# A change to a kernel

A Trainium2 kernel in raw Bass. Each change is traced through the code before it is run; then its result is given, and at the end why.

## The inputs

From the reference program:

~~~python
D_MODEL = 2048
BATCH = 1
SEQ = 512
DEPTH = 1
EXPAND = 2
D_MIX = EXPAND * D_MODEL
W_CONV = D_MIX // 2
W_ATTN = D_MIX - W_CONV
HEAD_DIM = 128
N_HEADS = W_ATTN // HEAD_DIM
CONV_WIDTH = 31
Q_BLOCK = 128
LN_EPS = 1e-5
DN_ALPHA = (2.0 * DEPTH) ** 0.25
DN_BETA = (8.0 * DEPTH) ** -0.25
SPLIT_SIZES = (
    W_CONV,
    W_CONV,
    W_CONV,
    W_ATTN,
    W_ATTN,
    W_ATTN,
    N_HEADS,
    W_ATTN,
)
D_IN = sum(SPLIT_SIZES)
kernel_name = "hybrid_conformer_conv_fox_attn_deepnorm"
_drawn_inputs = setup_inputs
def setup_inputs(seed: int = 0) -> dict:
    key = jax.random.key(seed)
    ks = jax.random.split(key, 12)
    x = jax.random.normal(ks[0], (BATCH, SEQ, D_MODEL), jnp.float32)
    w_in = jax.random.normal(ks[1], (D_MODEL, D_IN), jnp.float32) * D_MODEL ** -0.5
    b_small = 0.02 * jax.random.normal(ks[2], (D_IN,), jnp.float32)
    b_forget = 2.0 + 2.0 * jax.random.uniform(ks[3], (N_HEADS,), jnp.float32)
    f_off = sum(SPLIT_SIZES[:6])
    b_in = b_small.at[f_off:f_off + N_HEADS].set(b_forget)
    w_dw = jax.random.normal(ks[4], (CONV_WIDTH, W_CONV), jnp.float32) * CONV_WIDTH ** -0.5
    b_dw = 0.02 * jax.random.normal(ks[5], (W_CONV,), jnp.float32)
    g_conv_norm = 1.0 + 0.05 * jax.random.normal(ks[6], (W_CONV,), jnp.float32)
    b_conv_norm = 0.02 * jax.random.normal(ks[7], (W_CONV,), jnp.float32)
    w_out = jax.random.normal(ks[8], (D_MIX, D_MODEL), jnp.float32) * (D_MIX ** -0.5) * DN_BETA
    b_out = 0.02 * jax.random.normal(ks[9], (D_MODEL,), jnp.float32)
    g_post = 1.0 + 0.05 * jax.random.normal(ks[10], (D_MODEL,), jnp.float32)
    b_post = 0.02 * jax.random.normal(ks[11], (D_MODEL,), jnp.float32)
    return {"x": x, "w_in": w_in, "b_in": b_in, "w_dw": w_dw, "b_dw": b_dw,
            "g_conv_norm": g_conv_norm, "b_conv_norm": b_conv_norm,
            "w_out": w_out, "b_out": b_out, "g_post": g_post, "b_post": b_post}
def setup_inputs(seed=0):
    import zlib
    import numpy as np
    out = dict(_drawn_inputs(seed))
    spreads = {}
    factors = {'b_dw': 8.0, 'g_conv_norm': 7.41, 'b_conv_norm': 28.145, 'b_out': 3.336, 'b_post': 2.912}
    for name, (base, spread) in spreads.items():
        noise = np.random.default_rng([zlib.crc32(name.encode()), seed]).standard_normal(out[name].shape)
        drawn = base * np.exp(spread * noise) if base else spread * noise
        out[name] = __import__('jax').numpy.asarray(drawn.astype(out[name].dtype))
    for name, factor in factors.items():
        out[name] = (out[name] * factor).astype(out[name].dtype)
    return out
~~~

## The kernel

This version passes the check below. Parts that the changes do not touch are left out, as marked.

~~~python
import math
from contextlib import ExitStack
import concourse.bass as bass
from concourse import mybir
F32 = mybir.dt.float32
F32R = mybir.dt.float32r
BF16 = mybir.dt.bfloat16
ACT = mybir.ActivationFunctionType
ALU = mybir.AluOpType
AX = mybir.AxisListType
P = 128
SEQ = 512
D = 2048
KT = D // P
HALF = KT // 2
NT = SEQ // P
HEADS = D // P
TAPS = 31
PAD = TAPS - 1
LN_EPS = 1e-5
ALPHA = 2.0 ** 0.25
SCALE = 1.0 / math.sqrt(P)
MASKED = -1e37
PER_HEAD = 6
T_BODY = 1
T_GATE = T_BODY + PER_HEAD * HEADS
T_OUT = T_GATE + HEADS
OUT_PAIRS = HEADS
N_OUT = 2 * OUT_PAIRS
FIN = 8
SLOTS = 4
VAL, GLU, GATE_C, Q, K, V, GATE_A = range(7)
F_COL = 6 * D
BODY_KINDS = (Q, K, V, GATE_A, VAL, GLU)
BODY_TAPS = (7, 7, 7, 6, 5, 0)
B_DW, G_CN, B_CN = range(3)
NOW = {Q: (0, False), K: (1, False), V: (2, False), GATE_A: (3, True), VAL: (4, True), GLU: (5, True)}
PT_N = [SEQ - P * j for j in range(NT)]
PT_AT = [sum(PT_N[:j]) for j in range(NT + 1)]
PR_AT = [P * i * (i + 1) // 2 for i in range(NT + 1)]
def col_of(kind, i):
    return (F_COL + HEADS if kind == GATE_A else kind * D) + P * i
def build(nc, x, w_in, b_in, w_dw, b_dw, g_cn, b_cn, w_out, b_out, g_post, b_post, out, scratch):
    ctx = ExitStack()
    with ctx:
        def sb(name, shape, dt=F32, where=ctx):
            return where.enter_context(nc.sbuf_tensor(name, shape, dt))
        def sem(name):
            return ctx.enter_context(nc.semaphore(name))
        y = sb("y", [P, 2 * HEADS, SEQ])
        y_flat = y[:, :, :].rearrange("p a b -> p (a b)")
        raw = sb("raw", [P, 2, HALF * P])
        wh = sb("wh", [P, SLOTS, HALF * P], F32R)
        wl = sb("wl", [P, SLOTS, HALF * P], F32R)
        u = sb("u", [P, PAD + SEQ])
        tmp = sb("tmp", [P, SEQ])
        odd = sb("odd", [P, SEQ])
        csum = sb("csum", [P, SEQ])
        ident = sb("ident", [P, P])
        ident16 = sb("ident16", [P, P], BF16)
        mask16 = sb("mask16", [P, P], BF16)
        mean_w = sb("mean_w", [P, P])
        cols = sb("cols", [P, 7 * HEADS])
        hcols = sb("hcols", [P, 7 * HEADS])
        cn = sb("cn", [P, 3 * HEADS])
        hcn = sb("hcn", [P, 3 * HEADS])
        taps = sb("taps", [P, HEADS, TAPS])
        now = sb("now", [P, 6])
# ... lines 69 to 73 left out
        neg_max = sb("neg_max", [P, NT])
        row_sum = sb("row_sum", [P, NT])
        row_inv = sb("row_inv", [P, NT])
        stats = sb("stats", [P, NT, 4, 6])
        mv = sb("mv", [P, 2])
        var_eps = sb("var_eps", [P, 1])
        std = sb("std", [P, 1])
        rs = sb("rs", [P, 1])
        newton = sb("newton", [P, 1])
        first = ExitStack()
        parts = sb("parts", [P, 2 * PT_AT[NT]], F32R, first)
        v_t = sb("v_t", [P, SEQ], F32, first)
        vh = sb("vh", [P, NT * P], F32R, first)
        vl = sb("vl", [P, NT * P], F32R, first)
        probs = sb("probs", [P, PR_AT[NT]], F32, first)
        cum_q = sb("cum_q", [P, SEQ], F32R, first)
        cum_k = sb("cum_k", [P, SEQ], F32R, first)
        first.close()
        zbuf = sb("zbuf", [P, 4, SEQ])
        yh = sb("yh", [P, 2, SEQ], F32R)
        yl = sb("yl", [P, 2, SEQ], F32R)
        sq = sb("sq", [P, 3, SEQ])
        sq_odd = sb("sq_odd", [P, SEQ])
        rstd = sb("rstd", [P, SEQ])
        second = ExitStack()
        xh = sb("xh", [P, KT, SEQ], F32R, second)
        xl = sb("xl", [P, KT, SEQ], F32R, second)
        second.close()
        res = sb("res", [P, NT, D])
        bout_b = sb("bout_b", [P, D])
        gpost_b = sb("gpost_b", [P, D])
        bpost_b = sb("bpost_b", [P, D])
        yh_end = sb("yh_end", [P, 2, SEQ], F32R)
        yl_end = sb("yl_end", [P, 2, SEQ], F32R)
        ps = ctx.enter_context(nc.psum_tensor("ps", [P, 8, SEQ], F32))
        S0, V_BANK, O_BANK = 2, 6, 7
        qh, ql, kh, kl = (parts[:, SEQ * n:SEQ * (n + 1)] for n in range(4))
        pth, ptl = parts[:, 0:PT_AT[NT]], parts[:, PT_AT[NT]:]
        x_rows = y_flat[:, 0:NT * D].rearrange("p (t d) -> p t d", t=NT)
        rows = y_flat[:, NT * D:]
        cum4 = y_flat[0:HEADS, 12 * SEQ:16 * SEQ]
        fz, fa = probs[0:HEADS, 0:SEQ], probs[0:HEADS, SEQ:2 * SEQ]
        fm, fcum = v_t[0:HEADS, :], tmp[0:HEADS, :]
        x_loaded = [sem(f"x_loaded{c}") for c in range(4)]
        rows_loaded, bcast_loaded, stored = sem("rows_loaded"), sem("bcast_loaded"), sem("stored")
        raw_full = [sem("raw_full0"), sem("raw_full1")]
        cum_stored, cum_loaded = sem("cum_stored"), sem("cum_loaded")
        res_loaded = sem("res_loaded")
        const_done, vec_const = sem("const_done"), sem("vec_const")
        xt_turned, xh_done, xl_done = sem("xt_turned"), sem("xh_done"), sem("xl_done")
        cols_turned, cols_done = sem("cols_turned"), sem("cols_done")
        high_done, low_done, half_done = sem("high_done"), sem("low_done"), sem("half_done")
        f_act, f_vec = sem("f_act"), sem("f_vec")
        qk_high, qk_low = sem("qk_high"), sem("qk_low")
        vt_done, v_turned, vh_done, vl_done = sem("vt_done"), sem("v_turned"), sem("vh_done"), sem("vl_done")
        scores_done, max_done, negmax_done = sem("scores_done"), sem("max_done"), sem("negmax_done")
        exp_done, inv_done, probs_done = sem("exp_done"), sem("inv_done"), sem("probs_done")
        p_turned, pth_done, ptl_done, pv_done = sem("p_turned"), sem("pth_done"), sem("ptl_done"), sem("pv_done")
        now_done, nowz_done, nown_done = sem("now_done"), sem("nowz_done"), sem("nown_done")
        gate_read, gate_done, attn_done = sem("gate_read"), sem("gate_done"), sem("attn_done")
# ... lines 134 to 139 left out
        yh_done, yl_done = sem("yh_done"), sem("yl_done")
        res_scaled, res_ready, evac_done = sem("res_scaled"), sem("res_ready"), sem("evac_done")
        fin_vec, fin_act, row_done = sem("fin_vec"), sem("fin_act"), sem("row_done")
        sum_done = sem("sum_done")
        stats_done, scaled_done = sem("stats_done"), sem("scaled_done")
        block = ctx.enter_context(nc.Block())
        def ds(i, n):
            return bass.ds(i, n)
        @block.sync
        def _(sp):
            def load_in(t, col, second_first=False):
                for h in (1, 0) if second_first else (0, 1):
                    if not (second_first and h == 0):
                        sp.wait_ge(low_done, 2 * t + h - 1)
                    src = w_in[D // 2 * h:D // 2 * (h + 1), ds(col, P)]
                    sp.dma_start(raw[:, h, :].rearrange("p (k c) -> p k c", k=HALF),
                                 src.rearrange("(k p) c -> p k c", p=P)).then_inc(raw_full[h], 16)
            def load_out(t, row, half_cols):
                for h in range(2):
                    sp.wait_ge(low_done, 2 * t + h - 1)
                    sp.dma_start(raw[:, h, :], w_out[ds(row + P * h, P), half_cols * 1024:half_cols * 1024 + 1024]) \
                      .then_inc(raw_full[h], 16)
            def load_cum(h):
                sp.dma_start(cum_q[0:2, :].bitcast(F32),
                             scratch[ds(h, 1), 0:2 * SEQ].rearrange("a (r n) -> (a r) n", r=2)).then_inc(cum_loaded, 16)
                sp.dma_start(cum_k[2:4, :].bitcast(F32),
                             scratch[ds(h, 1), 2 * SEQ:4 * SEQ].rearrange("a (r n) -> (a r) n", r=2)).then_inc(cum_loaded, 16)
            def load_first(h):
                src = w_in[D // 2 * h:D // 2 * (h + 1), F_COL:F_COL + P]
                sp.dma_start(raw[:, h, :].rearrange("p (k c) -> p k c", k=HALF),
                             src.rearrange("(k p) c -> p k c", p=P)).then_inc(raw_full[h], 16)
            x_v = x.rearrange("a (t p) d -> p (a t) d", p=P)
            for c in range(4):
# ... lines 173 to 186 left out
            def body(i):
                for s, kind in enumerate(BODY_KINDS):
                    t = i * PER_HEAD + (T_BODY + s)
                    if s + 1 < PER_HEAD:
                        load_in(t + 1, col_of(BODY_KINDS[s + 1], 0) + i * P, BODY_KINDS[s + 1] == VAL)
                    if s == 1 and isinstance(i, int):
                        sp.wait_ge(f_vec, 7)
                        sp.dma_start(scratch, cum4).then_inc(cum_stored, 16)
                        sp.wait_ge(cum_stored, 16)
                        sp.wait_ge(const_done, 8)
                        load_cum(0)
            def next_cum(i):
                sp.wait_ge(scores_done, i * NT + NT)
                load_cum(i + 1)
# ... lines 201 to 225 left out
        def _(pool):
            nc.gpsimd.memset(ident[:, :], 0.0).then_inc(const_done, 1)
            nc.gpsimd.memset(ident16[:, :], 0.0).then_inc(const_done, 1)
            nc.gpsimd.memset(mask16[:, :], 0.0).then_inc(const_done, 1)
            pool.wait_ge(const_done, 3)
            nc.gpsimd.affine_select(out=ident[:, :], in_=ident[:, :], compare_op=ALU.not_equal, fill=1.0,
                                    base=0, pattern=[[-1, P]], channel_multiplier=1).then_inc(const_done, 1)
            nc.gpsimd.affine_select(out=ident16[:, :], in_=ident16[:, :], compare_op=ALU.not_equal, fill=1.0,
                                    base=0, pattern=[[-1, P]], channel_multiplier=1).then_inc(const_done, 1)
            nc.gpsimd.affine_select(out=mask16[:, :], in_=mask16[:, :], compare_op=ALU.is_ge, fill=MASKED,
                                    base=0, pattern=[[-1, P]], channel_multiplier=1).then_inc(const_done, 1)
            pool.wait_ge(vec_const, 4)
            nc.gpsimd.memset(cum_q[0:4, :].bitcast(F32), 1.0).then_inc(const_done, 1)
            nc.gpsimd.memset(cum_k[0:4, :].bitcast(F32), 1.0).then_inc(const_done, 1)
            pool.wait_ge(vec_const, 6)
            pool.wait_ge(conv_done, 1)
            nc.gpsimd.tensor_tensor(csum[:, :], csum[:, :], y[:, HEADS, :], ALU.add).then_inc(csum_done, 1)
            with nc.gpsimd.Fori(1, HEADS) as i:
                pool.wait_ge(conv_done, i + 1)
                pool.wait_ge(csum_done, i)
                nc.gpsimd.tensor_tensor(csum[:, :], csum[:, :], y[:, ds(HEADS + i, 1), :].rearrange("p a b -> p (a b)"),
                                        ALU.add).then_inc(csum_done, 1)
            pool.wait_ge(mean_done, 1)
            nc.gpsimd.memset(csum[:, :], 0.0).then_inc(sqe_done, 1)
            for j in range(0, HEADS, 2):
                pool.wait_ge(sq_done, j + 1)
                pool.wait_ge(sqe_done, j // 2 + 1)
                nc.gpsimd.tensor_tensor(csum[:, :], csum[:, :], sq[:, j % 3, :], ALU.add).then_inc(sqe_done, 1)
            def repeat_row(step, dst, src):
                pool.wait_ge(half_done, 2 * T_OUT + step)
                with nc.allow_non_contiguous_dma(reason="a row repeated over the partitions"):
                    nc.gpsimd.dma_start(dst[:, :], src.partition_broadcast(P)).then_inc(bcast_loaded, 16)
            repeat_row(1, bout_b, b_out)
            for t in range(NT):
                pool.wait_ge(half_done, 2 * T_OUT + 4 * (t + 1))
                nc.gpsimd.dma_start(res[:, t, :], x[0, P * t:P * (t + 1), :]).then_inc(res_loaded, 16)
                pool.wait_ge(res_loaded, 16 * (t + 1))
                nc.gpsimd.tensor_scalar(res[:, t, :], res[:, t, :], ALPHA, None, ALU.mult).then_inc(res_scaled, 1)
                pool.wait_ge(res_scaled, t + 1)
                if t == 0:
                    pool.wait_ge(bcast_loaded, 16)
                nc.gpsimd.tensor_tensor(res[:, t, :], res[:, t, :], bout_b[:, :], ALU.add).then_inc(res_ready, 1)
            repeat_row(24, gpost_b, g_post)
            repeat_row(28, bpost_b, b_post)
        @block.scalar
        def _(act):
            def high(t, par, h, lag=4):
                act.wait_ge(raw_full[h], 16 * (t + 1))
                if not isinstance(t, int) or t >= 2:
                    act.wait_ge(half_done, 2 * t + (h + 1 - lag))
                nc.scalar.activation(wh[:, 2 * par + h, :], raw[:, h, :], ACT.Copy).then_inc(high_done, 1)
            def bank_of(par):
                return ps[:, par, :]
            def bias_of(kind):
                return now[:, NOW[kind][0]:NOW[kind][0] + 1]
            def tile_done(t):
                act.wait_ge(half_done, 2 * t + 2)
            def x_high(kt):
                act.wait_ge(xt_turned, kt + 1)
                nc.scalar.activation(xh[:, kt, :], ps[:, S0 + kt % 4, :], ACT.Copy).then_inc(xh_done, 1)
# ... lines 286 to 311 left out
            act.wait_ge(f_vec, 3)
            nc.scalar.activation(cum4[:, 0:SEQ].bitcast(F32R), fcum, ACT.Copy).then_inc(f_act, 1)
            def glu_gate(t, i):
                tile_done(t)
                act.wait_ge(gate_done, i + 1)
                nc.scalar.activation(tmp[:, :], bank_of(0), ACT.Tanh, bias=bias_of(GLU), scale=0.5) \
                  .then_inc(glu_tanh, 1)
            def body(i, i0):
# ... lines 320 to 344 left out
                act.wait_ge(v_turned, i + 1)
                nc.scalar.activation(vh[:, :], ps[:, V_BANK, :], ACT.Copy).then_inc(vh_done, 1)
                tile_done(t + 3)
                nc.scalar.activation(v_t[:, :], bank_of(0), ACT.Identity,
# ... lines 349 to 384 left out
            def finish_conv(j, slot):
                act.wait_ge(norm_done, j + 1)
                if not isinstance(j, int) or j:
                    act.wait_ge(act_done, j)
                nc.scalar.activation(odd[:, :], sq[:, 0, :], ACT.Tanh, bias=now_n[:, 1:2], scale=now_n[:, 0:1]) \
                  .then_inc(aff_done, 1)
                nc.scalar.activation(sq[:, 1, :], sq[:, 0, :], ACT.Identity, bias=now_n[:, 1:2],
                                     scale=now_n[:, 0:1]).then_inc(aff_done, 1)
# ... lines 393 to 402 left out
            for j in range(HEADS):
                act.wait_ge(cent_done, j + 1)
                if j >= 3:
                    act.wait_ge(sqo_done if j % 2 == 0 else sqe_done, (j - 3) // 2 + 2)
                nc.scalar.activation(sq[:, j % 3, :], y[:, HEADS + j, :], ACT.Square).then_inc(sq_done, 1)
                if j == 7:
                    gate_c(t + 2, 2, 2, 1)
                    high(t + 4, 1, 0)
                    high(t + 4, 1, 1)
            def root():
                act.wait_ge(rstd_vec, 1)
                nc.scalar.activation(odd[:, :], sq_odd[:, :], ACT.Ln).then_inc(rstd_act, 1)
                act.wait_ge(rstd_act, 1)
                nc.scalar.activation(rstd[:, :], odd[:, :], ACT.Exp, scale=-0.5).then_inc(rstd_act, 1)
            def gate_step(j, s):
                gate_c(j + (T_GATE - 1), j - 1, (s - 1) % 4, s % 2)
                high(j + (T_GATE + 1), s % 2, 0)
                if isinstance(j, int) and j == 4:
                    high(j + (T_GATE + 1), s % 2, 1)
                    root()
                    finish_conv(j - 4, s)
                else:
                    finish_conv(j - 4, s)
                    high(j + (T_GATE + 1), s % 2, 1)
            for j in range(4, 8):
                gate_step(j, j % 4)
            with nc.scalar.Fori(2, HEADS // 4) as b:
                for s in range(4):
                    gate_step(b * 4 + s, s)
            def y_tile(k):
                return y[:, ds(k, 1), :].rearrange("p a b -> p (a b)")
            def split_y(slot, src):
                nc.scalar.activation(yh[:, slot, :], src, ACT.Copy).then_inc(yh_done, 1)
            def out_pair(pair, m, s, nxt, conv_tile=None):
                t = pair + T_OUT
                high(t + 1, s, 0, lag=3)
                split_y(1, y_tile(m * 2 + 1))
                if conv_tile is not None:
                    finish_conv(conv_tile, conv_tile % 4)
                high(t + 1, s, 1, lag=3)
                split_y(0, y_tile(nxt))
            act.wait_ge(attn_done, HEADS)
            split_y(0, y_tile(0))
            gate_c(T_OUT - 1, HEADS - 1, 3, 0)
            for m in range(4):
                out_pair(m, m, m % 2, 2 * m + 2, HEADS - 4 + m)
            with nc.scalar.Fori(2, OUT_PAIRS // 4) as b:
                for s in range(2):
                    out_pair(b * 2 + s, b * 2 + s, s, b * 4 + (2 * s + 2))
            act.wait_ge(yc_done, HEADS)
            with nc.scalar.Fori(OUT_PAIRS // 4, OUT_PAIRS // 2 - 1) as b:
                for s in range(2):
                    out_pair(b * 2 + s, b * 2 + s, s, b * 4 + (2 * s + 2))
            out_pair(OUT_PAIRS - 2, OUT_PAIRS - 2, 0, 2 * OUT_PAIRS - 2)
            out_pair(OUT_PAIRS - 1, OUT_PAIRS - 1, 1, 0)
            with nc.scalar.Fori(0, OUT_PAIRS // 2 - 1) as b:
                for s in range(2):
                    out_pair(b * 2 + (OUT_PAIRS + s), b * 2 + s, s, b * 4 + (2 * s + 2))
            t = T_OUT + N_OUT - 2
            high(t + 1, 0, 0, lag=3)
            split_y(1, y_tile(2 * OUT_PAIRS - 3))
            high(t + 1, 0, 1)
            for n in range(2):
                nc.scalar.activation(yh_end[:, n, :], y_tile(2 * OUT_PAIRS - 2 + n), ACT.Copy).then_inc(yh_done, 1)
            for n in range(NT):
                act.wait_ge(fin_vec, FIN * n + 4)
                nc.scalar.activation(std[:, :], var_eps[:, :], ACT.Sqrt).then_inc(fin_act, 1)
        @block.tensor
        def _(pe):
            def mm3(o, ah, al, bh, bl, start):
                nc.tensor.matmul(o, ah, bh, start=start, stop=False, skip_group_check=True)
                nc.tensor.matmul(o, ah, bl, start=False, stop=False, skip_group_check=True)
                return nc.tensor.matmul(o, al, bh, start=False, stop=True, skip_group_check=True)
            def half(t, par, h, beside=None):
                pe.wait_ge(low_done, 2 * t + (h + 1))
                for k in range(HALF):
                    if beside is not None:
                        beside(k)
                    a = slice(P * k, P * (k + 1))
                    last = mm3(ps[:, par, :], wh[:, 2 * par + h, a], wl[:, 2 * par + h, a],
                               xh[:, HALF * h + k, :], xl[:, HALF * h + k, :], h == 0 and k == 0)
                last.then_inc(half_done, 1)
            pe.wait_ge(const_done, 6)
            def turn_x(kt):
                if kt % 4 == 0:
                    pe.wait_ge(x_loaded[kt // 4], 16)
                if kt >= 4:
                    pe.wait_ge(xl_done, kt - 3)
                for n in range(NT):
                    last = nc.tensor.transpose(ps[:, S0 + kt % 4, P * n:P * (n + 1)],
                                               x_rows[:, n, P * kt:P * (kt + 1)], ident[:, :])
                last.then_inc(xt_turned, 1)
            for kt in range(HALF):
                turn_x(kt)
            pe.wait_ge(xl_done, HALF)
            half(0, 0, 0, lambda k: turn_x(HALF + k))
            pe.wait_ge(xl_done, KT)
# ... lines 500 to 504 left out
            for c in range(HEADS):
                last = nc.tensor.transpose(ps[:, O_BANK, TAPS * c:TAPS * (c + 1)], rows[0:TAPS, P * c:P * (c + 1)],
                                           ident[0:TAPS, 0:TAPS])
            last.then_inc(cols_turned, 1)
            def body(i, i0):
                t = i * PER_HEAD + T_BODY
# ... lines 511 to 526 left out
                for b in range(NT):
                    o, m, c = ps[:, S0 + b, 0:P * (b + 1)], slice(P * b, P * (b + 1)), slice(0, P * (b + 1))
                    nc.tensor.matmul(o, cum_q[:, m], cum_k[:, c], start=True, stop=False, skip_group_check=True)
                    nc.tensor.matmul(ps[:, S0 + b, m], ident16[:, :], mask16[:, :], start=False, stop=False,
                                     skip_group_check=True)
                    mm3(o, qh[:, m], ql[:, m], kh[:, c], kl[:, c], False).then_inc(scores_done, 1)
                half(t + 2, 1, 1)
                half(t + 3, 0, 0)
# ... lines 535 to 537 left out
                for b in range(NT):
                    last = nc.tensor.transpose(ps[:, V_BANK, P * b:P * (b + 1)], v_t[:, P * b:P * (b + 1)], ident[:, :])
                last.then_inc(v_turned, 1)
                half(t + 3, 0, 1)
                half(t + 4, 1, 0)
                pe.wait_ge(probs_done, i * NT + NT)
                for j in range(NT):
                    for b in range(j, NT):
                        last = nc.tensor.transpose(ps[:, S0 + j, P * (b - j):P * (b - j + 1)],
                                                   probs[:, PR_AT[b] + P * j:PR_AT[b] + P * (j + 1)], ident[:, :])
                    last.then_inc(p_turned, 1)
                half(t + 4, 1, 1)
                pe.wait_ge(gate_read, i * 2 + 2)
# ... lines 551 to 555 left out
                for j in range(NT):
                    a, c = slice(P * j, P * (j + 1)), slice(PT_AT[j], PT_AT[j + 1])
                    last = mm3(ps[:, O_BANK, P * j:SEQ], vh[:, a], vl[:, a], pth[:, c], ptl[:, c], j == 0)
                last.then_inc(pv_done, 1)
                half(t + 5, 0, 1)
            body(0, True)
# ... lines 562 to 582 left out
            nc.tensor.matmul(ps[:, O_BANK, :], mean_w[:, :], csum[:, :], start=True, stop=False)
            nc.tensor.matmul(ps[:, O_BANK, :], mean_w[:, :], sq_odd[:, :], start=False, stop=True).then_inc(var_done, 1)
            half(T_GATE + 4, 1, 1)
            for j in range(5, 8):
                pe.wait_ge(z_read, 2 * j - 2)
                half(T_GATE + j, (j + 1) % 2, 0)
                half(T_GATE + j, (j + 1) % 2, 1)
            with nc.tensor.Fori(2, HEADS // 4) as b:
                for s in range(4):
                    pe.wait_ge(z_read, b * 8 + (2 * s - 2))
                    half(b * 4 + (T_GATE + s), (s + 1) % 2, 0)
                    half(b * 4 + (T_GATE + s), (s + 1) % 2, 1)
            def bank(n, g):
                return (2 * n + g + 2) % 8
            def ready(step):
                pe.wait_ge(low_done, step + (2 * T_OUT + 1))
                pe.wait_ge(yl_done, step + 1)
            def slot_of(q):
                return (2 * T_OUT + q) % SLOTS
            def step_mm(step, q, tokens=range(NT), begin=False, own_y=True):
                for n in tokens:
                    for g in range(2):
                        a, c = slice(P * n, P * (n + 1)), slice(SEQ * g, SEQ * (g + 1))
                        at_end = q >= 2 and len(tokens) == 1 and own_y
                        high_y, low_y = (yh_end, yl_end) if at_end else (yh, yl)
                        last = mm3(ps[:, bank(n, g), :], high_y[:, q % 2, a], low_y[:, q % 2, a],
                                   wh[:, slot_of(q), c], wl[:, slot_of(q), c], begin)
                return last
            per_pass = 2 * OUT_PAIRS
            for p in range(2):
                at = p * per_pass
                ready(at)
                if p == 0:
                    pe.wait_ge(rstd_vec, 2)
                    pe.wait_ge(cent_done, HEADS)
                    pe.wait_ge(ptl_done, HEADS * NT)
                for n in range(NT):
                    for g in range(2):
                        if p == 0 and bank(n, g) < 2:
                            pe.wait_ge(z_read, 2 * HEADS)
                        if p == 1:
                            pe.wait_ge(evac_done, 2 * n + g + 1)
                        a, c = slice(P * n, P * (n + 1)), slice(SEQ * g, SEQ * (g + 1))
                        last = mm3(ps[:, bank(n, g), :], yh[:, 0, a], yl[:, 0, a],
                                   wh[:, slot_of(0), c], wl[:, slot_of(0), c], True)
                last.then_inc(half_done, 1)
                for q in range(1, 4):
                    ready(at + q)
                    step_mm(at + q, q).then_inc(half_done, 1)
                with nc.tensor.Fori(1, OUT_PAIRS // 2 - 1) as b:
                    for q in range(4):
                        ready(b * 4 + (at + q))
                        step_mm(b * 4 + (at + q), q).then_inc(half_done, 1)
                if p == 0:
                    for q in range(3):
                        ready(at + per_pass - 4 + q)
                        step_mm(at + per_pass - 4 + q, q).then_inc(half_done, 1)
                    ready(at + per_pass - 1)
                    for n in range(NT):
                        last = step_mm(at + per_pass - 1, 3, [n], own_y=False)
                        last.then_inc(sum_done if n < NT - 1 else half_done, 1)
            at = 2 * per_pass - 4
            for n, qs in ((0, (0, 1)), (1, (0, 1)), (0, (2, 3)), (1, (2, 3)), (2, (0, 1, 2, 3)), (3, (0, 1, 2, 3))):
                for q in qs:
                    if n == 0:
                        ready(at + q)
                    last = step_mm(at + q, q, [n])
                if qs[-1] == 3:
                    last.then_inc(half_done, 1)
        @block.vector
        def _(dve):
            vec = nc.vector
            def low(t, par, h):
                dve.wait_ge(high_done, 2 * t + (h + 1))
                vec.tensor_tensor(wl[:, 2 * par + h, :], raw[:, h, :], wh[:, 2 * par + h, :], ALU.subtract) \
                   .then_inc(low_done, 1)
            def col(table, kind, i):
                return table[:, ds(kind * HEADS + i, 1)]
            def y_tile(k):
                return y[:, ds(k, 1), :].rearrange("p a b -> p (a b)")
            vec.memset(mean_w[:, :], 1.0 / D).then_inc(vec_const, 1)
            vec.memset(one[:, :], 1.0).then_inc(vec_const, 1)
            vec.memset(cum_q[:, :].bitcast(F32), 0.0).then_inc(vec_const, 1)
            vec.memset(cum_k[:, :].bitcast(F32), 0.0).then_inc(vec_const, 1)
            vec.memset(u[:, 0:PAD], 0.0).then_inc(vec_const, 1)
            vec.memset(csum[:, :], 0.0).then_inc(vec_const, 1)
            def x_low(kt):
                dve.wait_ge(xh_done, kt + 1)
                vec.tensor_tensor(xl[:, kt, :], ps[:, S0 + kt % 4, :], xh[:, kt, :], ALU.subtract).then_inc(xl_done, 1)
            for kt in range(HALF):
                x_low(kt)
# ... lines 674 to 696 left out
            def conv_end(i):
                dve.wait_ge(tap_done, i * TAPS + TAPS)
                vec.tensor_tensor(y_tile(HEADS + i), y_tile(HEADS + i), odd[:, :], ALU.add).then_inc(conv_done, 1)
            def glu(i):
                dve.wait_ge(val_read, i + 1)
                dve.wait_ge(glu_tanh, i + 1)
                vec.scalar_tensor_tensor(out=u[:, PAD:], in0=tmp[:, :], scalar=1.0, in1=u[:, PAD:],
                                         op0=ALU.add, op1=ALU.mult).then_inc(u_done, 1)
                dve.wait_ge(u_done, i + 1)
            def body(i, i0):
                t = i * PER_HEAD + T_BODY
                at = [sum(BODY_TAPS[:s]) for s in range(PER_HEAD + 1)]
                def taps_of(s, part):
                    if i0:
                        return
                    mid = (at[s] + at[s + 1] + 1) // 2
                    lo, hi = (at[s], mid) if part == 0 else (mid, at[s + 1])
                    conv(i - 1, lo, min(hi, TAPS))
                    if lo < TAPS <= hi:
                        conv_end(i - 1)
# ... lines 717 to 728 left out
                vec.scalar_tensor_tensor(out=ql, in0=ps[:, 1, :], scalar=col(cols, Q, i), in1=qh,
                                         op0=ALU.add, op1=ALU.subtract).then_inc(qk_low, 1)
                low(t + 2, 1, 0)
                taps_of(1, 0)
# ... lines 733 to 735 left out
                vec.scalar_tensor_tensor(out=kl, in0=ps[:, 0, :], scalar=col(cols, K, i), in1=kh,
                                         op0=ALU.add, op1=ALU.subtract).then_inc(qk_low, 1)
                low(t + 3, 0, 0)
                taps_of(2, 0)
# ... lines 740 to 745 left out
                dve.wait_ge(max_done, i * NT + NT)
                vec.tensor_scalar(neg_max[:, :], row_max[:, :], -SCALE, None, ALU.mult).then_inc(negmax_done, 1)
                taps_of(2, 1)
                dve.wait_ge(exp_done, i * NT + NT)
                vec.reciprocal(row_inv[:, :], row_sum[:, :]).then_inc(inv_done, 1)
                dve.wait_ge(inv_done, i + 1)
                for b in range(NT):
                    pr = probs[:, PR_AT[b]:PR_AT[b + 1]]
                    vec.tensor_scalar(pr, pr, row_inv[:, b:b + 1], None, ALU.mult).then_inc(probs_done, 1)
                low(t + 4, 1, 0)
                taps_of(3, 0)
                low(t + 4, 1, 1)
                dve.wait_ge(vh_done, i + 1)
                vec.tensor_tensor(vl[:, :], ps[:, V_BANK, :], vh[:, :], ALU.subtract).then_inc(vl_done, 1)
                taps_of(3, 1)
                dve.wait_ge(gate_read, i * 2 + 2)
# ... lines 762 to 766 left out
                for j in range(NT):
                    dve.wait_ge(pth_done, i * NT + (j + 1))
                    c = slice(PT_AT[j], PT_AT[j + 1])
                    vec.tensor_tensor(ptl[:, c], ps[:, S0 + j, 0:PT_N[j]], pth[:, c], ALU.subtract).then_inc(ptl_done, 1)
                taps_of(4, 1)
                low(t + 6, 1, 0)
                low(t + 6, 1, 1)
                dve.wait_ge(pv_done, i + 1)
                dve.wait_ge(gate_done, i + 1)
                vec.tensor_tensor(y_tile(i), ps[:, O_BANK, :], y_tile(i), ALU.mult).then_inc(attn_done, 1)
            def forget():
                dve.wait_ge(f_act, 4)
# ... lines 779 to 782 left out
                dve.wait_ge(f_vec, 2)
                vec.tensor_scalar(fcum, fcum, 1.0 / SCALE, None, ALU.mult).then_inc(f_vec, 1)
                dve.wait_ge(f_act, 5)
                vec.tensor_tensor(cum4[:, SEQ:2 * SEQ].bitcast(F32R), fcum, cum4[:, 0:SEQ], ALU.subtract).then_inc(f_vec, 1)
                vec.tensor_scalar(cum4[:, 2 * SEQ:3 * SEQ], cum4[:, 0:SEQ], -1.0, None, ALU.mult).then_inc(f_vec, 1)
                dve.wait_ge(f_vec, 5)
                vec.tensor_scalar(cum4[:, 3 * SEQ:4 * SEQ], cum4[:, SEQ:2 * SEQ], -1.0, None, ALU.mult).then_inc(f_vec, 2)
            one_row = odd[0:HEADS, :]
            vec.memset(one_row, 1.0).then_inc(vec_const, 1)
# ... lines 792 to 795 left out
            def bias_z(j, par):
                if not isinstance(j, int) or j >= 2:
                    dve.wait_ge(z_read, j * 2 - 2)
                vec.tensor_copy(now_z[:, par:par + 1], col(hcols, GATE_C, j)).then_inc(nowz_done, 1)
            def gate(j, slot):
                dve.wait_ge(z_read, j * 2 + 2)
                vec.scalar_tensor_tensor(out=zbuf[:, slot, :], in0=tmp[:, :], scalar=1.0, in1=zbuf[:, slot, :],
                                         op0=ALU.add, op1=ALU.mult).then_inc(z_done, 1)
            def normed(j):
                dve.wait_ge(rstd_vec, 6)
                if not isinstance(j, int) or j:
                    dve.wait_ge(aff_done, j * 2)
                vec.tensor_copy(now_n[:, 0:1], hcn[:, ds(G_CN * HEADS + j, 1)]).then_inc(nown_done, 1)
                vec.tensor_copy(now_n[:, 1:2], hcn[:, ds(B_CN * HEADS + j, 1)]).then_inc(nown_done, 1)
                dve.wait_ge(nown_done, j * 2 + 2)
                vec.tensor_tensor(sq[:, 0, :], y_tile(HEADS + j), rstd[:, :], ALU.mult).then_inc(norm_done, 1)
            def gated(j, slot):
                dve.wait_ge(aff_done, j * 2 + 2)
                vec.scalar_tensor_tensor(out=y_tile(HEADS + j), in0=odd[:, :], scalar=1.0, in1=sq[:, 1, :],
                                         op0=ALU.add, op1=ALU.mult).then_inc(act_done, 1)
                dve.wait_ge(act_done, j + 1)
                dve.wait_ge(z_done, j + 1)
                vec.tensor_tensor(y_tile(HEADS + j), y_tile(HEADS + j), zbuf[:, slot, :], ALU.mult).then_inc(yc_done, 1)
            t, c = T_GATE, HEADS - 1
            for j in range(2):
# ... lines 821 to 836 left out
            low(t + 3, 0, 1)
            vec.memset(sq_odd[:, :], 0.0).then_inc(sqo_done, 1)
            def center(j):
                vec.tensor_tensor(y_tile(HEADS + j), y_tile(HEADS + j), ps[:, V_BANK, :], ALU.subtract).then_inc(cent_done, 1)
            def add_square(j):
                dve.wait_ge(sq_done, j + 1)
                dve.wait_ge(sqo_done, (j - 1) // 2 + 1)
                vec.tensor_tensor(sq_odd[:, :], sq_odd[:, :], sq[:, j % 3, :], ALU.add).then_inc(sqo_done, 1)
            dve.wait_ge(mean_done, 1)
            for j in range(HEADS):
# ... lines 847 to 855 left out
            def root():
                dve.wait_ge(var_done, 1)
                vec.tensor_scalar(sq_odd[:, :], ps[:, O_BANK, :], LN_EPS, None, ALU.add).then_inc(rstd_vec, 1)
                dve.wait_ge(rstd_act, 2)
                vec.tensor_tensor(odd[:, :], rstd[:, :], rstd[:, :], ALU.mult).then_inc(rstd_vec, 1)
                dve.wait_ge(rstd_vec, 2)
                vec.tensor_tensor(odd[:, :], odd[:, :], sq_odd[:, :], ALU.mult).then_inc(rstd_vec, 1)
                dve.wait_ge(rstd_vec, 3)
                vec.tensor_scalar(odd[:, :], odd[:, :], -0.5, 1.5, ALU.mult, ALU.add).then_inc(rstd_vec, 1)
                dve.wait_ge(rstd_vec, 4)
                vec.tensor_tensor(rstd[:, :], rstd[:, :], odd[:, :], ALU.mult).then_inc(rstd_vec, 2)
            def gate_step(j, s):
                gate(j - 1, (s - 1) % 4)
                bias_z(j, (s + 1) % 2)
                low(j + (T_GATE + 1), s % 2, 0)
                if isinstance(j, int) and j == 4:
                    low(j + (T_GATE + 1), s % 2, 1)
                    root()
                    normed(j - 4)
                else:
                    normed(j - 4)
                    low(j + (T_GATE + 1), s % 2, 1)
                gated(j - 4, s)
            for j in range(4, 8):
                gate_step(j, j % 4)
            with vec.Fori(2, HEADS // 4) as b:
                for s in range(4):
                    gate_step(b * 4 + s, s)
            def split_y(n, slot, src):
                dve.wait_ge(yh_done, n + 1)
                vec.tensor_tensor(yl[:, slot, :], src, yh[:, slot, :], ALU.subtract).then_inc(yl_done, 1)
            def out_pair(pair, m, s, nxt, conv_tile=None):
                t = pair + T_OUT
                if conv_tile is not None:
                    normed(conv_tile)
                low(t + 1, s, 0)
                split_y(pair * 2 + 1, 1, y_tile(m * 2 + 1))
                if conv_tile is not None:
                    gated(conv_tile, conv_tile % 4)
                low(t + 1, s, 1)
                split_y(pair * 2 + 2, 0, y_tile(nxt))
            split_y(0, 0, y_tile(0))
            gate(HEADS - 1, 3)
            for m in range(4):
                out_pair(m, m, m % 2, 2 * m + 2, HEADS - 4 + m)
            with vec.Fori(2, OUT_PAIRS // 2 - 1) as b:
                for s in range(2):
                    out_pair(b * 2 + s, b * 2 + s, s, b * 4 + (2 * s + 2))
            out_pair(OUT_PAIRS - 2, OUT_PAIRS - 2, 0, 2 * OUT_PAIRS - 2)
            out_pair(OUT_PAIRS - 1, OUT_PAIRS - 1, 1, 0)
            def add_result(p, n):
                for g in range(2):
                    r = res[:, n, 1024 * p + SEQ * g:1024 * p + SEQ * (g + 1)]
                    vec.tensor_tensor(r, ps[:, (2 * n + g + 2) % 8, :], r, ALU.add).then_inc(evac_done, 1)
            def row_stats(p, n):
                dve.wait_ge(evac_done, 8 * p + 2 * n + 2)
                for g in range(2 * p, 2 * p + 2):
                    ins = vec.bn_stats(stats[:, n, g, :], res[:, n, SEQ * g:SEQ * (g + 1)])
                return ins
            dve.wait_ge(res_ready, NT)
            for n in range(NT):
                if n < NT - 1:
                    dve.wait_ge(sum_done, n + 1)
                else:
                    dve.wait_ge(half_done, 2 * T_OUT + 2 * OUT_PAIRS)
                add_result(0, n)
            for m in range(4):
                out_pair(OUT_PAIRS + m, m, m % 2, 2 * m + 2)
                row_stats(0, m).then_inc(stats_done, 1)
            with vec.Fori(2, OUT_PAIRS // 2 - 1) as b:
                for s in range(2):
                    out_pair(b * 2 + (OUT_PAIRS + s), b * 2 + s, s, b * 4 + (2 * s + 2))
            t = T_OUT + N_OUT - 2
            low(t + 1, 0, 0)
            split_y(2 * N_OUT - 3, 1, y_tile(2 * OUT_PAIRS - 3))
            low(t + 1, 0, 1)
            for n in range(2):
                dve.wait_ge(yh_done, 2 * N_OUT - 1 + n)
                vec.tensor_tensor(yl_end[:, n, :], y_tile(2 * OUT_PAIRS - 2 + n), yh_end[:, n, :], ALU.subtract) \
                   .then_inc(yl_done, 1)
            dve.wait_ge(bcast_loaded, 48)
            dve.wait_ge(stats_done, NT)
            for n in range(NT):
                base = FIN * n
                dve.wait_ge(half_done, 2 * T_OUT + 2 * N_OUT - 4 + n + 1)
                add_result(1, n)
                row_stats(1, n).then_inc(fin_vec, 1)
                dve.wait_ge(fin_vec, base + 1)
                if n:
                    dve.wait_ge(row_done, 2 * n)
                vec.bn_aggr(mv[:, :], stats[:, n, :, :].rearrange("p a b -> p (a b)")).then_inc(fin_vec, 2)
                dve.wait_ge(fin_vec, base + 3)
                vec.tensor_scalar(var_eps[:, :], mv[:, 1:2], LN_EPS, None, ALU.add).then_inc(fin_vec, 1)
                for h in range(2):
                    r, c = res[:, n, 1024 * h:1024 * (h + 1)], slice(1024 * h, 1024 * (h + 1))
                    vec.scalar_tensor_tensor(out=r, in0=r, scalar=mv[:, 0:1], in1=gpost_b[:, c],
                                             op0=ALU.subtract, op1=ALU.mult).then_inc(scaled_done, 1)
                dve.wait_ge(fin_act, n + 1)
                vec.reciprocal(rs[:, :], std[:, :]).then_inc(fin_vec, 1)
                dve.wait_ge(fin_vec, base + 5)
                vec.scalar_tensor_tensor(out=newton[:, :], in0=rs[:, :], scalar=var_eps[:, :], in1=rs[:, :],
                                         op0=ALU.mult, op1=ALU.mult).then_inc(fin_vec, 1)
                dve.wait_ge(fin_vec, base + 6)
                vec.tensor_scalar(newton[:, :], newton[:, :], -0.5, 1.5, ALU.mult, ALU.add).then_inc(fin_vec, 1)
# ... lines 960 to 967 left out
_INS = ["x", "w_in", "b_in", "w_dw", "b_dw", "g_conv_norm", "b_conv_norm", "w_out", "b_out", "g_post", "b_post"]
def kernel(**inputs):
# ... lines 970 to 974 left out
    for name in _INS:
        a = np.ascontiguousarray(inputs[name])
        arrays[f"in_{name}_dram"] = a
        args.append(nc.dram_tensor(f"in_{name}_dram", a.shape, mybir.dt.from_np(a.dtype), kind="ExternalInput").ap())
    out = nc.dram_tensor("out_0_dram", (1, SEQ, D), F32, kind="ExternalOutput").ap()
    scratch = nc.dram_tensor("forget_sums_dram", (HEADS, 4 * SEQ), F32).ap()
# ... lines 981 to 984 left out
~~~

## The check

Each version is built for the chip and then run in the instruction-level simulator with its race detector on. The run must end, and the outputs must be finite and agree with the reference within bounds. A version can fail by a data race, a semaphore race, a deadlock, NaN or inf, wrong values, a read of memory that it has not written, or a refusal by the build. The simulator fills memory that was never written with NaN and refuses most reads of bytes that still belong to an earlier tile.

## Change 1, to the kernel above

~~~diff
--- before.py
+++ after.py
@@ -29,6 +29,10 @@
 N_OUT = 2 * OUT_PAIRS
 FIN = 8
 SLOTS = 4
+OUT_STEPS = 2 * N_OUT
+PER_PASS = 2 * OUT_PAIRS
+END = 8
+E0 = OUT_STEPS - END
 VAL, GLU, GATE_C, Q, K, V, GATE_A = range(7)
 F_COL = 6 * D
 BODY_KINDS = (Q, K, V, GATE_A, VAL, GLU)
@@ -47,6 +51,10 @@
             return where.enter_context(nc.sbuf_tensor(name, shape, dt))
         def sem(name):
             return ctx.enter_context(nc.semaphore(name))
+        ends = ExitStack()
+        wh_last = sb("wh_last", [P, 4, HALF * P], F32R, ends)
+        wl_last = sb("wl_last", [P, 4, HALF * P], F32R, ends)
+        ends.close()
         y = sb("y", [P, 2 * HEADS, SEQ])
         y_flat = y[:, :, :].rearrange("p a b -> p (a b)")
         raw = sb("raw", [P, 2, HALF * P])
@@ -89,11 +97,14 @@
         cum_q = sb("cum_q", [P, SEQ], F32R, first)
         cum_k = sb("cum_k", [P, SEQ], F32R, first)
         first.close()
+        yh_last = sb("yh_last", [P, 4, SEQ], F32R, first)
+        yl_last = sb("yl_last", [P, 4, SEQ], F32R, first)
+        first.close()
         zbuf = sb("zbuf", [P, 4, SEQ])
+        sq = sb("sq", [P, 3, SEQ])
+        sq_odd = sb("sq_odd", [P, SEQ])
         yh = sb("yh", [P, 2, SEQ], F32R)
         yl = sb("yl", [P, 2, SEQ], F32R)
-        sq = sb("sq", [P, 3, SEQ])
-        sq_odd = sb("sq_odd", [P, SEQ])
         rstd = sb("rstd", [P, SEQ])
         second = ExitStack()
         xh = sb("xh", [P, KT, SEQ], F32R, second)
@@ -112,6 +123,8 @@
         x_rows = y_flat[:, 0:NT * D].rearrange("p (t d) -> p t d", t=NT)
         rows = y_flat[:, NT * D:]
         cum4 = y_flat[0:HEADS, 12 * SEQ:16 * SEQ]
+        def end_y(ring, last, end, q):
+            return last[:, q, :] if q < 4 else ring[:, q % 2, :] if q < 6 else end[:, q - 6, :]
         fz, fa = probs[0:HEADS, 0:SEQ], probs[0:HEADS, SEQ:2 * SEQ]
         fm, fcum = v_t[0:HEADS, :], tmp[0:HEADS, :]
         x_loaded = [sem(f"x_loaded{c}") for c in range(4)]
@@ -455,15 +468,21 @@
                     out_pair(b * 2 + s, b * 2 + s, s, b * 4 + (2 * s + 2))
             out_pair(OUT_PAIRS - 2, OUT_PAIRS - 2, 0, 2 * OUT_PAIRS - 2)
             out_pair(OUT_PAIRS - 1, OUT_PAIRS - 1, 1, 0)
-            with nc.scalar.Fori(0, OUT_PAIRS // 2 - 1) as b:
+            with nc.scalar.Fori(0, OUT_PAIRS // 2 - 2) as b:
                 for s in range(2):
                     out_pair(b * 2 + (OUT_PAIRS + s), b * 2 + s, s, b * 4 + (2 * s + 2))
-            t = T_OUT + N_OUT - 2
-            high(t + 1, 0, 0, lag=3)
-            split_y(1, y_tile(2 * OUT_PAIRS - 3))
-            high(t + 1, 0, 1)
-            for n in range(2):
-                nc.scalar.activation(yh_end[:, n, :], y_tile(2 * OUT_PAIRS - 2 + n), ACT.Copy).then_inc(yh_done, 1)
+            out_pair(N_OUT - 6, OUT_PAIRS - 6, 0, PER_PASS - END - 2)
+            act.wait_ge(half_done, 2 * T_OUT + E0 - 2)
+            split_y(1, y_tile(PER_PASS - END - 1))
+            for q in range(END):
+                t, h = T_OUT + (E0 + q) // 2, q % 2
+                act.wait_ge(raw_full[h], 16 * (t + 1))
+                if q >= 4:
+                    act.wait_ge(half_done, 2 * T_OUT + E0 - 1 + h)
+                o = wh_last[:, q, :] if q < 4 else wh[:, (2 * T_OUT + q) % SLOTS, :]
+                nc.scalar.activation(o, raw[:, h, :], ACT.Copy).then_inc(high_done, 1)
+                nc.scalar.activation(end_y(yh, yh_last, yh_end, q), y_tile(PER_PASS - END + q), ACT.Copy) \
+                  .then_inc(yh_done, 1)
             for n in range(NT):
                 act.wait_ge(fin_vec, FIN * n + 4)
                 nc.scalar.activation(std[:, :], var_eps[:, :], ACT.Sqrt).then_inc(fin_act, 1)
@@ -599,18 +618,23 @@
                 pe.wait_ge(yl_done, step + 1)
             def slot_of(q):
                 return (2 * T_OUT + q) % SLOTS
-            def step_mm(step, q, tokens=range(NT), begin=False, own_y=True):
+            def step_mm(q, tokens=range(NT)):
                 for n in tokens:
                     for g in range(2):
                         a, c = slice(P * n, P * (n + 1)), slice(SEQ * g, SEQ * (g + 1))
-                        at_end = q >= 2 and len(tokens) == 1 and own_y
-                        high_y, low_y = (yh_end, yl_end) if at_end else (yh, yl)
-                        last = mm3(ps[:, bank(n, g), :], high_y[:, q % 2, a], low_y[:, q % 2, a],
-                                   wh[:, slot_of(q), c], wl[:, slot_of(q), c], begin)
+                        last = mm3(ps[:, bank(n, g), :], yh[:, q % 2, a], yl[:, q % 2, a],
+                                   wh[:, slot_of(q), c], wl[:, slot_of(q), c], False)
                 return last
-            per_pass = 2 * OUT_PAIRS
+            def end_mm(q, n, g):
+                a, c = slice(P * n, P * (n + 1)), slice(SEQ * g, SEQ * (g + 1))
+                if q < 4:
+                    high_w, low_w = wh_last[:, q, c], wl_last[:, q, c]
+                else:
+                    high_w, low_w = (w[:, slot_of(q), c] for w in (wh, wl))
+                return mm3(ps[:, bank(n, g), :], end_y(yh, yh_last, yh_end, q)[:, a], end_y(yl, yl_last, yl_end, q)[:, a],
+                           high_w, low_w, False)
             for p in range(2):
-                at = p * per_pass
+                at = p * PER_PASS
                 ready(at)
                 if p == 0:
                     pe.wait_ge(rstd_vec, 2)
@@ -628,27 +652,27 @@
                 last.then_inc(half_done, 1)
                 for q in range(1, 4):
                     ready(at + q)
-                    step_mm(at + q, q).then_inc(half_done, 1)
-                with nc.tensor.Fori(1, OUT_PAIRS // 2 - 1) as b:
+                    step_mm(q).then_inc(half_done, 1)
+                with nc.tensor.Fori(1, PER_PASS // 4 - (1 if p == 0 else 2)) as b:
                     for q in range(4):
                         ready(b * 4 + (at + q))
-                        step_mm(b * 4 + (at + q), q).then_inc(half_done, 1)
+                        step_mm(q).then_inc(half_done, 1)
                 if p == 0:
                     for q in range(3):
-                        ready(at + per_pass - 4 + q)
-                        step_mm(at + per_pass - 4 + q, q).then_inc(half_done, 1)
-                    ready(at + per_pass - 1)
+                        ready(at + PER_PASS - 4 + q)
+                        step_mm(q).then_inc(half_done, 1)
+                    ready(at + PER_PASS - 1)
                     for n in range(NT):
-                        last = step_mm(at + per_pass - 1, 3, [n], own_y=False)
-                        last.then_inc(sum_done if n < NT - 1 else half_done, 1)
-            at = 2 * per_pass - 4
-            for n, qs in ((0, (0, 1)), (1, (0, 1)), (0, (2, 3)), (1, (2, 3)), (2, (0, 1, 2, 3)), (3, (0, 1, 2, 3))):
-                for q in qs:
-                    if n == 0:
-                        ready(at + q)
-                    last = step_mm(at + q, q, [n])
-                if qs[-1] == 3:
-                    last.then_inc(half_done, 1)
+                        step_mm(3, [n]).then_inc(sum_done if n < NT - 1 else half_done, 1)
+            for n, qs in ((0, range(4)), (1, range(4)), (0, range(4, END)), (1, range(4, END)),
+                          (2, range(END)), (3, range(END))):
+                for g in range(2):
+                    for q in qs:
+                        if n == 0 and g == 0:
+                            ready(E0 + q)
+                        last = end_mm(q, n, g)
+                    if qs[-1] == END - 1:
+                        last.then_inc(half_done, 1)
         @block.vector
         def _(dve):
             vec = nc.vector
@@ -903,8 +927,10 @@
                     out_pair(b * 2 + s, b * 2 + s, s, b * 4 + (2 * s + 2))
             out_pair(OUT_PAIRS - 2, OUT_PAIRS - 2, 0, 2 * OUT_PAIRS - 2)
             out_pair(OUT_PAIRS - 1, OUT_PAIRS - 1, 1, 0)
-            def add_result(p, n):
+            def add_result(p, n, before=None):
                 for g in range(2):
+                    if before is not None:
+                        dve.wait_ge(half_done, before + g + 1)
                     r = res[:, n, 1024 * p + SEQ * g:1024 * p + SEQ * (g + 1)]
                     vec.tensor_tensor(r, ps[:, (2 * n + g + 2) % 8, :], r, ALU.add).then_inc(evac_done, 1)
             def row_stats(p, n):
@@ -922,23 +948,26 @@
             for m in range(4):
                 out_pair(OUT_PAIRS + m, m, m % 2, 2 * m + 2)
                 row_stats(0, m).then_inc(stats_done, 1)
-            with vec.Fori(2, OUT_PAIRS // 2 - 1) as b:
+            with vec.Fori(2, OUT_PAIRS // 2 - 2) as b:
                 for s in range(2):
                     out_pair(b * 2 + (OUT_PAIRS + s), b * 2 + s, s, b * 4 + (2 * s + 2))
-            t = T_OUT + N_OUT - 2
-            low(t + 1, 0, 0)
-            split_y(2 * N_OUT - 3, 1, y_tile(2 * OUT_PAIRS - 3))
-            low(t + 1, 0, 1)
-            for n in range(2):
-                dve.wait_ge(yh_done, 2 * N_OUT - 1 + n)
-                vec.tensor_tensor(yl_end[:, n, :], y_tile(2 * OUT_PAIRS - 2 + n), yh_end[:, n, :], ALU.subtract) \
-                   .then_inc(yl_done, 1)
+            out_pair(N_OUT - 6, OUT_PAIRS - 6, 0, PER_PASS - END - 2)
+            split_y(E0 - 1, 1, y_tile(PER_PASS - END - 1))
+            for q in range(END):
+                dve.wait_ge(high_done, 2 * T_OUT + E0 + q + 1)
+                if q < 4:
+                    high_w, low_w = wh_last[:, q, :], wl_last[:, q, :]
+                else:
+                    high_w, low_w = (w[:, (2 * T_OUT + q) % SLOTS, :] for w in (wh, wl))
+                vec.tensor_tensor(low_w, raw[:, q % 2, :], high_w, ALU.subtract).then_inc(low_done, 1)
+                dve.wait_ge(yh_done, E0 + q + 1)
+                vec.tensor_tensor(end_y(yl, yl_last, yl_end, q), y_tile(PER_PASS - END + q),
+                                  end_y(yh, yh_last, yh_end, q), ALU.subtract).then_inc(yl_done, 1)
             dve.wait_ge(bcast_loaded, 48)
             dve.wait_ge(stats_done, NT)
             for n in range(NT):
                 base = FIN * n
-                dve.wait_ge(half_done, 2 * T_OUT + 2 * N_OUT - 4 + n + 1)
-                add_result(1, n)
+                add_result(1, n, 2 * T_OUT + E0 + 2 * n)
                 row_stats(1, n).then_inc(fin_vec, 1)
                 dve.wait_ge(fin_vec, base + 1)
                 if n:
~~~

### Trace

1. Hunks in order.
   - Constants: `OUT_STEPS`=64, `PER_PASS`=32, `END`=8, `E0`=56.
   - SBUF: `wh_last`/`wl_last` under `y`; `yh_last`/`yl_last` under `zbuf`, `sq`, `sq_odd`; `yh`, `yl` move behind `sq_odd`.
   - `end_y` picks the y buffer for end step q.
   - Scalar: pass 1 loop bound `OUT_PAIRS // 2 - 2`, an extra `out_pair`, and an 8-step tail touching `wh_last`, `wh`, `yh_last`, `yh`, `yh_end`, `high_done`, `yh_done`.
   - Tensor: `step_mm` simplified, `end_mm` added, pass 1 loop shortened, `half_done` incremented per (n, g) at the end.
   - Vector: `add_result` waits per g; the loop bound, extra `out_pair` and 8-step tail match the scalar ones.

2. Layout of `ends`. `wh_last` and `wl_last` take 16 KiB each per partition. With 2 KiB per y tile, `wh_last` covers y tiles 0-7 and `wl_last` covers 8-15. Does anything still need those tiles? The end steps read tiles 24-31. The tail first waits `half_done` at 2 * T_OUT + E0 - 2 = 226 + 54 = 280, so steps 0-53 are complete, each behind its `yl_done` wait, and y reads through tile 21 are over. The `wl_last` writer is the vector engine, behind `high_done` and `yh_done` values set after scalar's old reads. The overlay itself is ordered.

3. Layout of `first`. `parts` spans 0-10240 bytes, `v_t` to 12288, `vh` to 14336, `vl` to 16384, `probs` to 21504, `cum_q` to 23552, `cum_k` to 25600. Now `zbuf` is 0-8192, `sq` 8192-14336, `sq_odd` 14336-16384, `yh` to 20480 and `yl` to 24576. `yh_last` equals `zbuf`, and `yl_last` equals `sq` plus `sq_odd`. Their previous users end in pass 0 (`gated`, `normed`, `finish_conv`), and `attn_done` at HEADS, which depends on `pv_done`, precedes the first `yh` write. No new peak arises, since all of this fits below what followed before. Nothing breaks here.

4. Tensor counts. T_GATE = 97 and T_OUT = 113, so `half_done` is 226 when the output product starts. Pass 0: 1 + 3 + 6*4 + 4 = 32 steps. Pass 1: 1 + 3, then `Fori(1, 6)` with b = 1..5 gives 20, so steps 32-55 and `half_done` = 282. The end adds 8, two per n. Vector waits 226 + 56 + 2n + g + 1 = 283 for n=0,g=0 and 290 for n=3,g=1. These agree.

5. Is the upper bound of `Fori` exclusive? In the passing code pass 0 runs m = 0..3 statically, `Fori(2, 4)` gives m = 4..7, `Fori(4, 7)` gives 8..13, then 14 and 15 follow explicitly. Exclusive is the only reading that makes this complete. The old pass 1 `Fori(0, 7)` gives m = 0..13, and the tail handles m = 14.

6. The new scalar loop, by hand. `Fori(0, OUT_PAIRS // 2 - 2)` is `Fori(0, 6)`, b = 0..5.
   - First trip: pairs 16 and 17, nxt 2 and 4.
   - Middle, b=3: pairs 22 and 23, nxt 14 and 16.
   - Last, b=5: pairs 26 and 27, nxt 22 and 24.

   Then `out_pair(N_OUT - 6, OUT_PAIRS - 6, 0, PER_PASS - END - 2)` is pair 26, m=10, nxt 22. Pair 26 has already run. Vector's `Fori(2, 6)` after m = 0..3 likewise covers pairs 20-27, then calls pair 26 again. Is there a way for both to be right? The tail starts at step 56, weights of pair 28. `out_pair(27)` already did `high(28)` and both halves of it, and `split_y(0, y_tile(24))` for step 56. So pairs 27 (via the repeated `out_pair(26)`) and 28 (via the tail) are processed twice.

7. Counters after the loop: `high_done` = 284 rather than 282, covering steps through 57, and `yh_done` = 1 + 2*28 = 57. The repeated call issues `high(T_OUT + 27, 0, 0)`. It waits `raw_full[0]` at 16 * 141, and `half_done` at 2*140 + 1 - 3 = 278. Both were satisfied earlier: `out_pair(27)` waited `raw_full[0]` at 16 * 142 and, in its h=1 half, `half_done` at 282 + 2 - 3 = 281. So the repeated `high` runs straight away.

8. What does it touch? It reads `raw[:, 0, :]`. The sync engine's `load_out` for tile T_OUT + 29 = 142 waits only `low_done` at 2*142 - 1 = 283, which vector's `low(T_OUT + 28, 1, 0)` provides during `out_pair(27)`. From then on the DMA may write `raw[:, 0, :]`. Scalar's repeated read comes after its own `high(28)` reads, and `low_done` 283 says nothing about it. The exact call sites of `load_out` are left out, but that helper and its wait are printed and unchanged. The DMA write and this read are unordered.

9. The same call writes weights. For h=1 it writes `wh[:, 1, :]` after `half_done` >= 279, with 281 already observed. Slot 1 belongs to step 55 (281 % 4 = 1), whose completion is `half_done` 282. The tensor engine in step 55 reads `wh[:, 1, ...]`, released by `low_done` >= 226 + 55 + 1 = 282 and `yl_done` >= 56, both reachable from the earlier calls. Nothing makes scalar await 282 before this write. Likewise `split_y(1, y_tile(21))` rewrites `yh[:, 1, :]`, which step 55 reads.

10. Vector's side: the repeated `low(T_OUT + 27, 0, 0)` waits `high_done` >= 281, long met, so it reads `wh[:, 0, :]` while scalar's repeated `high` may be writing it. `split_y(53, 1, ...)` waits `yh_done` >= 54, also stale, and rewrites `yl[:, 1, :]` under step 55. The stale waits remove the cross-engine order throughout. The architecture page of the Trainium skill states that engines run in parallel and synchronize only through semaphores, so program position supplies nothing.

11. Could a hang come first? Every wait of the repeated call is already met, counters only run ahead, and the tensor engine can proceed through step 55. No wait in this stretch lacks its increment. A semaphore race? `high_done`, `low_done`, `yh_done` and `yl_done` each have a single incrementing engine in this stretch, so that class is weaker. Numerically, wrong weights and y tiles would follow, since raw for pair 28 or 29 lands in slots of step 55 and y tile 21 replaces 23. That shows only at the output comparison.

12. Operands in the tail are legal: scalar and vector write SBUF F32R tiles, and matmul operands are F32R in SBUF. Rows of `wh_last` are 1024 wide, as `c` requires. No build refusal appears.

13. Weighing: the overlays and the `half_done` arithmetic hold, but both producer loops are one trip too long for the following `out_pair(26)`. The first expected consequence is unordered access to `wh`, `yh`, `yl` and `raw` around step 55, ahead of the wrong values that would otherwise be seen. The forecast is a data race.

Verdict before the run: it fails with a data race (chance of passing: 3 in 100).

### Result

The version failed with a data race.

~~~text
RaceCondition: Single-core race (core 0)
READ(raw) without proper synchronization with prior op WRITE(raw) that updates raw_full0 to 2288, but this READ only waited on raw_full0 >= 2272. The prior op is SDMA packets on HWDGE queue of SP (qSPDynamicHW) engines 0,1,2,3,4,5,6,7,8,9,10,11,12,13,14,15 (#328 on engine 0).
Prior Instruction I-394 :  SP DMACopy out=[dt.float32@raw_set:[[2048, 128], [1, 1024]], R64[SP_bcreg0_lo:SP_bcreg0_hi]] in=[dt.float32@in_w_out_dram_set:R[SP_tmp_392][[2048, 128], [1, 1024]], R64[SP_bcreg0_lo:SP_bcreg0_hi]] queue=qSPDynamicHW mode=Copy oob_is_err=True cce_op=AluOpType.bypass single_packet=False ant_dge_precooked=True  update:S[raw_full0]+=16
Current Instruction I-1464 : ACT Activation wait:S[half_done]>=278 out=[dt.float32r@wh_set:[[4096, 128], [1, 1024]]] in=[dt.float32@raw_set:[[2048, 128], [1, 1024]], 0, 1, 0] func=ActivationFunctionType.Copy  update:S[high_done]++1
~~~

## Trying a fix

Step 8 found this fault: the repeated `out_pair(26)` runs `high` for tile 140 (`half_done` >= 278), having waited `raw_full0` only to 2272 = 16 * 142, while the load of tile 142 raises it to 2288. Ending both producer loops after pair 25 removes the repeat and vector's twin.

~~~diff
--- before.py
+++ after.py
@@ -469,5 +469,5 @@
             out_pair(OUT_PAIRS - 2, OUT_PAIRS - 2, 0, 2 * OUT_PAIRS - 2)
             out_pair(OUT_PAIRS - 1, OUT_PAIRS - 1, 1, 0)
-            with nc.scalar.Fori(0, OUT_PAIRS // 2 - 2) as b:
+            with nc.scalar.Fori(0, OUT_PAIRS // 2 - 3) as b:
                 for s in range(2):
                     out_pair(b * 2 + (OUT_PAIRS + s), b * 2 + s, s, b * 4 + (2 * s + 2))
@@ -949,5 +949,5 @@
                 out_pair(OUT_PAIRS + m, m, m % 2, 2 * m + 2)
                 row_stats(0, m).then_inc(stats_done, 1)
-            with vec.Fori(2, OUT_PAIRS // 2 - 2) as b:
+            with vec.Fori(2, OUT_PAIRS // 2 - 3) as b:
                 for s in range(2):
                     out_pair(b * 2 + (OUT_PAIRS + s), b * 2 + s, s, b * 4 + (2 * s + 2))
~~~

Scalar now loops over pairs 16-25 and vector over 20-25; pair 26 follows once. `high_done` and `low_done` enter the tail at 282, and `yh_done` reaches 56 with y tile 23. The tail waits of 280, 281 and 282 then release each reused slot after its last reader. No space or new wait is added. What remains is a hidden fault in the overlays or in left-out lines, which the printed counts do not suggest. Chance of passing: 90 in 100.

The patched version passed the check.

The pass confirms that stopping both loops after pair 25 cures the fault, adding no order and giving up neither an overlap nor a part of the change. It also clears the new overlays and the tail's waits in the simulator; the patched version was not run on a chip. The scalar and vector bounds were tested together only, so neither alone is proven. The printed code shows no third place with the slip.

## Why change 1 failed

A read of `raw` must be ordered against every load that writes the same bytes: after the load that it consumes, and before the next refill is released. The message reports a read that is not ordered against the refill. Before the change, scalar's and vector's last loops ended just before the tail's first tile. Each `high` waited for its own load, and `load_out` waited on `low_done` until that half had been split.

A chip is exposed to the same fault: the architecture page of the Trainium skill says that engines synchronize only through semaphores. The chip was not run.

The trace in hindsight. The forecast was right. Step 6 decided it by running the last trip and finding pair 26 called again. Step 8 named the very pair in the message. The values 278 and 2272 (as 16 * 142) of step 7 and 283 of step 8 recount correctly.

One comparison in step 7 is false: `high_done` is 284 after the loop, but a loop of the right length, ending at pair 25, leaves 280 there. The 282 is the right value before the tail, where the failing version has 286. The forecast does not rest on it.

Step 8 rested in part on the unprinted call sites of `load_out`; the message confirms that write. The further overlaps on `wh`, `yh` and `yl` in steps 9 and 10 come from the same extra trip, which the patched version does not have.

To carry over. When a change shortens a pipelined loop and peels iterations after it, compute the loop's last index on each engine and check that the first peeled call has the next index, since an extra trip can leave the waits of the repeated call already met.
